# A change to a kernel

A Trainium2 kernel in Tile for eight cores. Each change is traced through the code before it is run; then its result is given, and at the end why.

## The inputs

From the reference program:

~~~python
D_MODEL = 2048
BATCH = 1
SEQ = 512
DEPTH = 2
GRID_W = 64
CTX_LEN = 256
D_MLSTM = D_MODEL // 2
N_MLSTM_HEADS = 4
MLSTM_HEAD_DIM = D_MLSTM // N_MLSTM_HEADS
MLSTM_CHUNK = 64
QK_CONV = 3
N_DIR = 2
D_POOL = D_MODEL - D_MLSTM
POOL_WINDOWS = (2, 4, 8, 16)
N_POOL_GROUPS = len(POOL_WINDOWS)
POOL_GROUP_DIM = D_POOL // N_POOL_GROUPS
N_GATE = 2 * N_DIR * N_MLSTM_HEADS
N_IN_EVEN = 5 * D_MLSTM + N_GATE + 2 * D_POOL
EVEN_SPLITS = (D_MLSTM, 2 * D_MLSTM, 3 * D_MLSTM, 4 * D_MLSTM, 5 * D_MLSTM,
               5 * D_MLSTM + N_GATE, 5 * D_MLSTM + N_GATE + D_POOL)
D_SGU = D_MODEL
N_SGU_HEADS = 8
SGU_HEAD_DIM = D_SGU // N_SGU_HEADS
SGU_CHUNK = 128
N_IN_ODD = 3 * D_SGU
N_EVEN = (DEPTH + 1) // 2
N_ODD = DEPTH // 2
DEEPNORM_ALPHA = (2.0 * DEPTH) ** 0.25
DEEPNORM_BETA = (8.0 * DEPTH) ** -0.25
LN_EPS = 1e-5
kernel_name = "hybrid_mlstm_pool_sgu_deepnorm_prefix"
_drawn_inputs = setup_float32
def setup_float32(seed: int = 0) -> dict:
    key = jax.random.key(0)
    ks = jax.random.split(key, 24)
    def nrm(k, shape, s):
        return jax.random.normal(k, shape, jnp.float32) * s
    d = D_MODEL
    fgate_base = jnp.linspace(3.0, 6.0, N_MLSTM_HEADS, dtype=jnp.float32)
    return {
        "x": nrm(ks[0], (BATCH, SEQ, d), 1.0),
        "c": nrm(ks[1], (BATCH, d), 1.0),
        "ctx": nrm(ks[2], (BATCH, CTX_LEN, d), 1.0),
        "c_ctx": nrm(ks[3], (d,), 1.0),
        "ada_w": nrm(ks[4], (DEPTH, d, 3 * d), 0.5 * d ** -0.5),
        "ada_b": nrm(ks[5], (DEPTH, 3 * d), 0.02),
        "post_ln_g": 1.0 + nrm(ks[6], (DEPTH, d), 0.05),
        "post_ln_b": nrm(ks[7], (DEPTH, d), 0.02),
        "w_in_even": nrm(ks[8], (N_EVEN, d, N_IN_EVEN), d ** -0.5),
        "conv_qk": nrm(ks[9], (N_EVEN, QK_CONV, 2 * D_MLSTM), QK_CONV ** -0.5),
        "b_igate": nrm(ks[10], (N_EVEN, N_DIR, N_MLSTM_HEADS), 0.1),
        "b_fgate": fgate_base + nrm(ks[11], (N_EVEN, N_DIR, N_MLSTM_HEADS), 0.1),
        "mh_norm_g": 1.0 + nrm(ks[12], (N_EVEN, D_MLSTM), 0.05),
        "pool_w": nrm(ks[13], (N_EVEN, N_POOL_GROUPS, POOL_GROUP_DIM, POOL_GROUP_DIM), POOL_GROUP_DIM ** -0.5),
        "pool_scale": 1.0 + nrm(ks[14], (N_EVEN, D_POOL), 0.1),
        "w_out_even": nrm(ks[15], (N_EVEN, D_MLSTM + D_POOL, d), DEEPNORM_BETA * (D_MLSTM + D_POOL) ** -0.5),
        "w_in_odd": nrm(ks[16], (N_ODD, d, N_IN_ODD), d ** -0.5),
        "sgu_ln_g": 1.0 + nrm(ks[17], (N_ODD, D_SGU), 0.05),
        "sgu_ln_b": nrm(ks[18], (N_ODD, D_SGU), 0.02),
        "w_sp": nrm(ks[19], (N_ODD, N_SGU_HEADS, SGU_CHUNK, SGU_CHUNK), SGU_CHUNK ** -0.5),
        "b_sp": 1.0 + nrm(ks[20], (N_ODD, N_SGU_HEADS, SGU_CHUNK), 0.1),
        "w_out_odd": nrm(ks[21], (N_ODD, D_SGU, d), DEEPNORM_BETA * D_SGU ** -0.5),
    }
def setup_float32(seed=0):
    import zlib
    import numpy as np
    out = dict(_drawn_inputs(seed))
    spreads = {}
    factors = {'ctx': 8.0,
     'c_ctx': 5.511,
     'ada_b': 5.491,
     'conv_qk': 127.835,
     'b_igate': 200.0,
     'b_fgate': 3.694,
     'mh_norm_g': 8.0,
     'pool_scale': 8.0,
     'sgu_ln_g': 8.0,
     'sgu_ln_b': 47.264,
     'b_sp': 7.679}
    for name, (base, spread) in spreads.items():
        noise = np.random.default_rng([zlib.crc32(name.encode()), seed]).standard_normal(out[name].shape)
        drawn = base * np.exp(spread * noise) if base else spread * noise
        out[name] = __import__('jax').numpy.asarray(drawn.astype(out[name].dtype))
    for name, factor in factors.items():
        out[name] = (out[name] * factor).astype(out[name].dtype)
    return out
def setup_inputs():
    return {k: jnp.asarray(v).astype(jnp.bfloat16) for k, v in setup_float32(0).items()}
~~~

## The kernel

This version passes the check below. Parts that the changes do not touch are left out, as marked.

~~~python
import math
import numpy as np
from concourse import bass, mybir
from concourse.kernels.custom_comms.operand import DstId, remote_transfer
from concourse.libnrt import (
    TRN2_NUM_CORES_PER_NODE as NODE,
    PhysicalAddress,
    get_dma_mask_from_physical,
    logical_to_physical_core_id,
)
BF = mybir.dt.bfloat16
F32 = mybir.dt.float32
# ... lines 13 to 15 left out
ALPHA = (2.0 * 2) ** 0.25
EPS = 1e-5
# ... lines 18 to 30 left out
def kernel(tc, ins, outs):
    nc = tc.nc
    P = 128
# ... lines 34 to 40 stand in the diff
    win_d = ins["w_in_even"][0].rearrange("(k p) n -> p k n", p=P)
    wod_d = ins["w_in_odd"][0].rearrange("(k p) n -> p k n", p=P)
    wout0_d = ins["w_out_even"][0].rearrange("(k p) n -> p k n", p=P)
    wout1_d = ins["w_out_odd"][0].rearrange("(k p) n -> p k n", p=P)
    sbp = tc.sbuf_pool(name="sb", bufs=1)
    psp = tc.psum_pool(name="ps", bufs=8)
    with sbp as sb, psp as ps, tc.manual_schedule(engines={mybir.EngineType.PE}):
        def T(shape, dt, name, **kw):
            return sb.tile(shape, dt, name=name, **kw)
        def bank(name, shape=None, dt=F32):
            return ps.tile(shape or [P, 512], dt, name=name, tag="b")
        xl = [T([P, 8, 512], BF, f"xl{j}") for j in range(2)]
        xc = T([P, 8, 2, 256], BF, "xc")
        qk_o = T([P, 1280], BF, "qk_o")
        r_o = T([P, 512], BF, "r_o")
        hs_o = T([P, 8], F32, "hs_o")
        yp_all = T([P, 8, 512], BF, "yp_all")
# ... lines 58 to 74 stand in the diff
        xs = T([P, 6, 256], BF, "xs")
        nc.scalar.dma_start(
            out=xs[:, 2:6, :], in_=x_d.rearrange("(a p) n -> p a n", p=P)[:, :, bass.ds(apid * 256, 256)]
        )
        nc.scalar.dma_start(
            out=xs[:, 0:2, :], in_=ctx_d.rearrange("(a p) n -> p a n", p=P)[:, :, bass.ds(apid * 256, 256)]
        )
        ada0 = T([P, 16, 2, 256], BF, "ada0", tag="W0")
        ada_v = ada_d.rearrange("l (k p) (s n) -> l p k s n", p=P, s=3)
# ... lines 84 to 89 left out
        adab_r = T([1, 2, 3, 256], BF, "adab_r")
# ... lines 91 to 96 left out
        bg_r = T([1, 2, 2, 4], BF, "bg_r")
# ... lines 98 to 100 left out
        wk, wq = wkq[:, 0, :, :], wkq[:, 1, :, :]
        wvug = T([P, 16, 260], BF, "wvug", tag="W3")
        woz = T([P, 16, 256], BF, "woz", tag="W4")
        wzp = T([P, 16, 128], BF, "wzp")
        wg = T([P, 16, 16], BF, "wg")
        ptab = T([P, P], F32, "ptab")
# ... lines 107 to 109 left out
        def load(out, in_, gate=None):
            if gate is not None:
                eng, d, s_ = gate
                if eng is nc.scalar:
                    eng.copy(d, s_)
                else:
                    eng.tensor_copy(d, s_)
            nc.sync.dma_start(out=out, in_=in_)
        def win(c0, n=128):
            return win_d[:, :, bass.ds(pid * 128 + c0, n)]
        load(wg[:], win_d[:, :, 5120:5136])
        load(wk, win(1024))
        idb = T([P, P], BF, "idb")
        idrev = T([P, 2 * P], F32, "idrev")
        ident, rev = idrev[:, :P], idrev[:, P:]
        nc.vector.memset(idb[:], 0.0)
        nc.vector.memset(idrev[:], 0.0)
        for t_, cm, base in ((idb[:], -1, 0), (ident, -1, 0), (rev, 1, -(P - 1))):
# ... lines 128 to 133 stand in the diff
        nc.gpsimd.memset(ones_p[:], 1.0)
        ones_f = T([P, P], F32, "ones_f")
# ... lines 136 to 154 left out
        vaug = T([P, 6, 130], BF, "vaug")
        nc.gpsimd.memset(vaug[:, :, 128:130], 2.0)
        lnln = T([P, 1], F32, "lnln")
# ... lines 158 to 160 left out
        sil = T([P, 16, 2], BF, "sil")
        nc.scalar.activation(sil[:].rearrange("p k s -> p s k"), cT_ps[:].rearrange("p (s k) -> p s k", s=2), ACT.Silu)
        cols = T([P, 16], F32, "cols")
        xT = T([P, 2, 768], BF, "xT", tag="xT")
        for j in range(2):
            tp = bank(f"xt{j}", [P, 768], BF)
# ... lines 167 to 170 left out
        for s in range(2):
            for j in range(2):
                pt = ps4[2 * s + j]
# ... lines 174 to 217 left out
        for i, nm in enumerate(("sgu_ln_g", "sgu_ln_b", "post_ln_g", "post_ln_b")):
# ... lines 219 to 222 left out
        with tc.collective(
            replica_groups=GROUPS, shared_outs=[t[:] for t in shared], sems=len(RECV)
        ) as cc:
            sem_of = dict(zip(RECV, cc.sems))
            def gather(name, dst, src, pattern):
                s = sem_of[name]
                inc = cc.remote_dma_broadcast_einops(dst, src, remote_sem=s, repeat=pattern)
                cc.wait_inc(s, inc, acquire=[dst])
            def to_partner(name, dst, src):
                s = sem_of[name]
                n = 0
                for arm in tc.SwitchCoreId([mybir.EngineType.Pool], n=4 * NODE):
                    me = arm.logical % 8
                    peer = arm.logical - me + (me ^ 1)
                    phys = logical_to_physical_core_id(peer, arm.node_id_4, trn_type="TRN2")
                    pa = PhysicalAddress.from_phys(phys)
                    mask = get_dma_mask_from_physical(arm.pa.phys, phys)
                    n = bin(mask).count("1")
                    assert n == 16
                    cc.remote_dma_fused([
                        remote_transfer(
                            dst_ids=[DstId(rid=pa.rid, pnc=pa.pnc)], dma_engine_mask=mask,
                            remote_sem=s.sem, src=src, dst=dst,
                        )
                    ])
                cc.wait_inc(s, n, acquire=[dst])
            gather("xl0", xl[0][:], xm_l[0][:], "R p f -> S p R f")
            gather("xl1", xl[1][:], xm_l[1][:], "R p f -> S p R f")
            gather("xc", xc[:], xm_c[:], "R p j f -> S p R j f")
            def kmm(out, lhsT_f, rhs_f, first=True, last=True, js=(0, 1)):
                ks = [(r, j) for j in js for r in range(8)]
                for i, (r, j) in enumerate(ks):
                    nc.tensor.matmul(
# ... lines 256 to 264 stand in the diff
                nc.scalar.activation(c1[:], src[:, 0:n], ACT.Copy, scale=cols[:, t0 + 1 : t0 + 2])
                nc.vector.scalar_tensor_tensor(
                    c1[:, 1:n], src[:, 0 : n - 1], cols[:, t0 : t0 + 1], c1[:, 1:n], mult, add
                )
                nc.vector.scalar_tensor_tensor(
# ... lines 270 to 297 stand in the diff
                nc.vector.tensor_copy(g2t[:, 0, p0 : p0 + 2, :], pt[:, :, c0 : c0 + 4 : 2])
                for b in range(2):
                    nc.vector.tensor_copy(g2t[:, 1, p1 + b, :], pt[:, 1 - b, c0 + 1 : c0 + 4 : 2])
            u_sb = T([P, 4, 128], BF, "u_sb")
            for a in range(2):
                pt = bank(f"ug{a}", [P, 2, 132])
# ... lines 304 to 308 left out
                put_gates(pt, 0, 2 + 2 * a, 4 - 2 * a)
                nc.scalar.copy(u_sb[:, 2 * a : 2 * a + 2, :], pt[:, :, 4:132])
            vc_ps = bank("vc_ps", [P, 2, 132])
            for b in range(2):
                kmm(vc_ps[:, b, :], lambda r, j: xc[:, r, j, b * 128 : b * 128 + 128],
                    lambda r, j: wvug[:, 2 * r + j, 0:132], last=False)
                nc.tensor.matmul(vc_ps[:, b, :], lhsT=ones_r[:], rhs=bg[:, 0:132], start=False, stop=True)
            put_gates(vc_ps, 128, 0, 0)
# ... lines 317 to 323 stand in the diff
                nc.vector.tensor_tensor_scan(
                    ex[:, d, 1:6], ones_f[:, 0:5], spl[:, d, 0:5], 0.0, mult, add
                )
            v_ps = bank("v_ps")
            def v_block(t):
                kmm(v_ps[:, t * 128 : t * 128 + 128], lambda r, j: xl[j][:, r, t * 128 : t * 128 + 128],
                    lambda r, j: wvug[:, 2 * r + j, 0:128])
# ... lines 331 to 337 stand in the diff
                                 start=True, stop=True)
            r_s = T([P, 512], BF, "r_s")
            nc.scalar.copy(r_s[:], rt_ps[:])
            to_partner("r", r_o[:], r_s[:])
            v_block(2)
            nf_ps = bank("nf_ps", [P, 2, 6])
# ... lines 344 to 385 left out
            mc_ps = bank("mc_ps", [P, 2, 12])
            for d in range(2):
                nc.tensor.matmul(mc_ps[:, d, :], lhsT=(m12 if d == 0 else m12r)[:], rhs=ident[0:12, 0:12], start=True, stop=True)
# ... lines 389 to 396 stand in the diff
            for s in range(6):
                for d in range(2):
# ... lines 399 to 415 left out
                    pf[d][s] = w
            g3 = vaug[0:1, 2, 0:1]
            adag0 = T([P, 16, 256], BF, "adag0", tag="W5")
# ... lines 419 to 424 stand in the diff
            nc.vector.scalar_tensor_tensor(gzp[:], tzp[:], 1.0, zp_ps[:], add, mult)
            c2_ps = bank("c2_ps", [P, 10], BF)
            nc.tensor.transpose(c2_ps[:], rows2[:], idb[0:10, 0:10])
            nc.vector.tensor_copy(cols[:, 6:16], c2_ps[:])
            hcols = T([P, 2], F32, "hcols")
            nc.vector.tensor_scalar(hcols[:], cols[:, 6:8], 0.5, None, mult)
            yp_ps = bank("yp_ps")
            nc.tensor.matmul(yp_ps[:], lhsT=pw[:, 0, :], rhs=r_s[:], start=True, stop=False)
            nc.tensor.matmul(yp_ps[:], lhsT=pw[:, 1, :], rhs=r_o[:], start=False, stop=True)
# ... lines 434 to 439 stand in the diff
                pt = bank(f"oz{t}", [P, 256])
                kmm(pt[:], lambda r, j: xl[j][:, r, t * 128 : t * 128 + 128], lambda r, j: woz[:, 2 * r + j, :])
                nc.scalar.activation(th_o[:, t, :], pt[:, 0:128], ACT.Tanh, scale=0.5)
                tz = T([P, 128], BF, "tz", tag="tz", bufs=2)
                nc.scalar.activation(tz[:], pt[:, 128:256], ACT.Tanh, scale=0.5)
                nc.vector.scalar_tensor_tensor(gz[:, t, :], tz[:], 1.0, pt[:, 128:256], add, mult)
            def s_block(s):
                sp = bank(f"s{s}")
                nc.tensor.matmul(sp[:], lhsT=qk[:, 512 + s * 128 : 640 + s * 128], rhs=qk[:, 0:512], start=True, stop=False)
                nc.tensor.matmul(sp[:], lhsT=qk_o[:, 512 + s * 128 : 640 + s * 128], rhs=qk_o[:, 0:512], start=False, stop=True)
                for d in range(2):
                    lo, hi = rng[d, s]
                    nc.vector.tensor_tensor(pf[d][s][:, lo:hi], sp[:, lo:hi], pf[d][s][:, lo:hi], mult)
# ... lines 453 to 457 left out
            s_block(3)
            oz_block(2)
# ... lines 460 to 526 stand in the diff
                    nc.tensor.matmul(cps[:, j : j + 1], lhsT=adab_r[:, l, 2, j * 128 : j * 128 + 128], rhs=ones_r[:, 0:1],
                                     start=True, stop=False)
                    for k in range(16):
# ... lines 530 to 536 stand in the diff
                                     rhs=ident, start=True, stop=True)
                g = T([P, 256], F32, f"gate_s{nm}")
# ... lines 539 to 589 stand in the diff
                    nc.tensor.matmul(op[t][:], lhsT=yp_all[:, r, t * 128 : t * 128 + 128], rhs=wout0[:, 8 + r, :],
                                     start=r == 0, stop=False)
            op_p(0)
# ... lines 593 to 716 stand in the diff
~~~

## The check

Each version is built for the chip and then run in the instruction-level simulator with its race detector on. The run must end, and the outputs must be finite and agree with the reference within bounds. A version can fail by a data race, a semaphore race, a deadlock, NaN or inf, wrong values, a read of memory that it has not written, or a refusal by the build. The simulator fills memory that was never written with NaN and refuses most reads of bytes that still belong to an earlier tile. Tile gives a tile its slot at its first write; tiles of one tag take their slots in the order in which the code first writes them, while other ready work may be reordered; a deadlock over slots is found when the kernel is built.

## Change 1, to the kernel above

~~~diff
--- before.py
+++ after.py
@@ -34,7 +34,6 @@
     mult, add, sub = ALU.mult, ALU.add, ALU.subtract
     pid = nc.sync.partition_id()
     apid = nc.scalar.partition_id()
-    vpid = nc.vector.partition_id()
     pooltab_d = nc.inline_tensor(_pool_tables(), name="pooltab")
     x_d, ctx_d = ins["x"][0], ins["ctx"][0]
     ada_d = ins["ada_w"]
@@ -58,17 +57,19 @@
         ym_b = T([P, 2, 8, 256], BF, "ym_b")
         s0_all = [T([P, 8, 4], F32, f"s0_all{h}") for h in range(2)]
         sv_all = [T([P, 8, 4], F32, f"sv_all{h}") for h in range(2)]
-        s1_all = [T([P, 8, 4], F32, f"s1_all{h}") for h in range(2)]
+        s1_all = [T([P, 8, 2], F32, f"s1_all{t}") for t in range(4)]
         shared = [*xl, xc, qk_o, r_o, hs_o, yp_all, ym_b, *s0_all, *sv_all, *s1_all]
         ym_all = [ym_b[:, h, :, :] for h in range(2)]
-        x1_all = [t[:].rearrange("p r (j f) -> p r j f", j=2) for t in xl]
-        y1_all = [
-            yp_all[:].rearrange("p r (j f) -> p r j f", j=2),
-            ym_b[:].rearrange("p h r f -> p (h r f)").rearrange("p (r j f) -> p r j f", r=8, j=2),
+        def by_tile(ap):
+            return ap.rearrange("p (b r j f) -> p b r j f", b=2, r=8, j=2)
+        x1_all = [by_tile(t[:].rearrange("p r f -> p (r f)")) for t in xl]
+        y1_all = [by_tile(yp_all[:].rearrange("p r f -> p (r f)")), by_tile(ym_b[:].rearrange("p h r f -> p (h r f)"))]
+        fin_all = [
+            b_.rearrange("p (b r n) -> p b r n", b=2, r=8)
+            for b_ in (xc[:].rearrange("p r j f -> p (r j f)"), xl[0][:].rearrange("p r f -> p (r f)"))
         ]
-        fin_all = [xc[:], xl[0][:].rearrange("p r (j f) -> p r j f", j=2)]
-        RECV = ("xl0", "xl1", "xc", "qk", "r", "hs", "yp", "ym0", "ym1", "s00", "s01", "x10", "x11",
-                "sv0", "sv1", "y10", "y11", "s10", "s11", "fin0", "fin1")
+        RECV = ("xl0", "xl1", "xc", "qk", "r", "hs", "yp", "ym0", "ym1", "s00", "s01", "sv0", "sv1",
+                *(f"{n}{t}" for n in ("x1", "y1", "s1", "fin") for t in range(4)))
         crow = T([32, P], BF, "crow")
         nc.sync.dma_start(out=crow[0:16, :], in_=ins["c"][0].rearrange("(k p) -> k p", p=P))
         nc.sync.dma_start(out=crow[16:32, :], in_=ins["c_ctx"].rearrange("(k p) -> k p", p=P))
@@ -128,6 +129,8 @@
             nc.gpsimd.affine_select(
                 out=t_, in_=t_, pattern=[[1, P]], compare_op=ALU.not_equal, fill=1.0, base=base, channel_multiplier=cm
             )
+        bg = T([1, 260], BF, "bg")
+        nc.vector.memset(bg[:], 0.0)
         ones_r = T([1, P], BF, "ones_r")
         nc.vector.memset(ones_r[:], 1.0)
         ones_p = T([P, P], BF, "ones_p")
@@ -256,9 +259,7 @@
                         out, lhsT=lhsT_f(r, j), rhs=rhs_f(r, j),
                         start=first and i == 0, stop=last and i == len(ks) - 1,
                     )
-            k_ps, q_ps = bank("k_ps"), bank("q_ps")
-            for pt, w in ((k_ps, wk), (q_ps, wq)):
-                kmm(pt[:], lambda r, j: w[:, 2 * r + j, :], lambda r, j: xl[j][:, r, :])
+            k_ps, kc_ps, q_ps = bank("k_ps"), bank("kc_ps"), bank("q_ps")
             qk = T([P, 1280], BF, "qk")
             def conv_silu(dst, src, n, t0):
                 c1 = T([P, n], F32, "cv", tag=f"cv{n}", bufs=2)
@@ -270,28 +271,27 @@
                     c1[:, 0 : n - 1], src[:, 1:n], cols[:, t0 + 2 : t0 + 3], c1[:, 0 : n - 1], mult, add
                 )
                 nc.scalar.activation(dst, c1[:], ACT.Silu)
+            kmm(k_ps[:], lambda r, j: wk[:, 2 * r + j, :], lambda r, j: xl[j][:, r, :])
             conv_silu(qk[:, 768:1280], k_ps, 512, 3)
-            conv_silu(qk[:, 0:512], q_ps, 512, 0)
-            kc_ps = bank("kc_ps")
             kmm(kc_ps[:, 0:256], lambda r, j: wk[:, 2 * r + j, :], lambda r, j: xc[:, r, j, :])
             conv_silu(qk[:, 512:768], kc_ps, 256, 3)
+            kmm(q_ps[:], lambda r, j: wq[:, 2 * r + j, :], lambda r, j: xl[j][:, r, :])
+            conv_silu(qk[:, 0:512], q_ps, 512, 0)
+            to_partner("qk", qk_o[:], qk[:])
             g2 = qk[0:1, 512:513]
             load(wzp[:], win(6160), (nc.scalar, wzp[0:1, 0, 0:1], g2))
             load(woz[:, :, 0:128], win(3072), (nc.scalar, woz[0:1, 0, 0:1], g2))
             load(woz[:, :, 128:256], win(4096), (nc.scalar, woz[0:1, 0, 128:129], g2))
             to_partner("qk", qk_o[:], qk[:])
-            for k2 in range(1):
-                nc.vector.tensor_copy(
-                    wvug[:, :, 128:132],
-                    wg[:].rearrange("p k (j h) -> p k j h", h=4)[:, :, :, bass.ds(vpid // 2, 1)].rearrange(
-                        "p k j o -> p k (j o)"
-                    ),
-                )
-            bg = T([1, 260], BF, "bg")
-            nc.vector.memset(bg[:], 0.0)
-            nc.vector.tensor_copy(
+            nc.scalar.copy(
+                wvug[:, :, 128:132],
+                wg[:].rearrange("p k (j h) -> p k j h", h=4)[:, :, :, bass.ds(apid // 2, 1)].rearrange(
+                    "p k j o -> p k (j o)"
+                ),
+            )
+            nc.scalar.copy(
                 bg[:, 128:132],
-                bg_r[:].rearrange("p a b h -> p (a b) h")[:, :, bass.ds(vpid // 2, 1)].rearrange("p j o -> p (j o)"),
+                bg_r[:].rearrange("p a b h -> p (a b) h")[:, :, bass.ds(apid // 2, 1)].rearrange("p j o -> p (j o)"),
             )
             g2t = T([P, 2, 6, 2], F32, "g2t")
             def put_gates(pt, c0, p0, p1):
@@ -317,7 +317,7 @@
             nc.scalar.copy(vaug[:, 0:2, 0:128], vc_ps[:, :, 0:128])
             spl = T([P, 2, 6], F32, "spl")
             warm = T([1, 2], F32, "warm")
-            nc.scalar.activation(warm[:, 0:1], qk[0:1, 512:513], ACT.Softplus)
+            nc.scalar.activation(warm[:, 0:1], qk[0:1, 0:1], ACT.Softplus)
             nc.scalar.activation(spl[:], g2t[:, :, :, 1], ACT.Softplus, scale=-1.0)
             nc.scalar.activation(warm[:, 1:2], spl[0:1, 0, 0:1], ACT.Exp, scale=-1.0)
             for d in range(2):
@@ -331,7 +331,7 @@
             v_block(0)
             v_block(1)
             ptab_b = T([P, P], BF, "ptab_b")
-            nc.gpsimd.tensor_copy(ptab_b[:], ptab[:])
+            nc.vector.tensor_copy(ptab_b[:], ptab[:])
             rt_ps = bank("rt_ps")
             for t in range(4):
                 nc.tensor.matmul(rt_ps[:, t * 128 : t * 128 + 128], lhsT=u_sb[:, t, :], rhs=ptab_b[:],
@@ -389,8 +389,9 @@
             fa = T([P, 2, 4], F32, "fa")
             for d in range(2):
                 nc.vector.tensor_tensor(fa[:, d, :], nf[:, d, 2:6], mc_ps[:, d, 6 * d + 2 : 6 * d + 6], sub)
-            flp = T([P, 2, 4], F32, "flp")
-            nc.scalar.activation(flp[:], fa[:], ACT.Exp, bias=lnln[:])
+            flp = T([P, 4, 2], F32, "flp")
+            nc.scalar.activation(flp[:, :, 0], fa[:, 0, :], ACT.Exp, bias=lnln[:])
+            nc.scalar.activation(flp[:, :, 1], fa[:, 1, ::-1], ACT.Exp, bias=lnln[:])
             zp_part(12, 16)
             pf = [[None] * 6, [None] * 6]
             rng = {}
@@ -419,6 +420,18 @@
             load(adag0[:], ada_v[0, :, :, 2, bass.ds(pid * 256, 256)], (nc.scalar, adag0[0:1, 0, 0:1], g3))
             wout0 = T([P, 16, 256], BF, "wout0")
             load(wout0[:], wout0_d[:, :, bass.ds(pid * 256, 256)], (nc.scalar, wout0[0:1, 0, 0:1], g3))
+            ada1 = T([P, 16, 2, 256], BF, "ada1", tag="W0")
+            for q in range(2):
+                load(ada1[:, :, q, :], ada_v[1, :, :, q, bass.ds(pid * 256, 256)], (nc.scalar, ada1[0:1, 0, q, 0:1], g3))
+            wsp = T([P, P], BF, "wsp")
+            nc.sync.dma_start(out=wsp[:], in_=ins["w_sp"][0][bass.ds(pid, 1), :, :].rearrange("o p n -> p (o n)"))
+            bsp_r = T([1, P], BF, "bsp_r")
+            nc.sync.dma_start(out=bsp_r[:], in_=ins["b_sp"][0][bass.ds(pid, 1), :])
+            pln = T([P, 4, 256], BF, "pln")
+            for i, (nm, l) in enumerate((("post_ln_g", 0), ("post_ln_b", 0), ("post_ln_g", 1), ("post_ln_b", 1))):
+                nc.sync.dma_start(
+                    out=pln[:, i, :], in_=ins[nm][l, bass.ds(pid * 256, 256)].partition_broadcast(P)
+                )
             tzp = T([P, 512], BF, "tzp")
             nc.scalar.activation(tzp[:], zp_ps[:], ACT.Tanh, scale=0.5)
             gzp = T([P, 512], F32, "gzp", tag="gzp")
@@ -434,6 +447,13 @@
             yp = T([P, 512], BF, "yp")
             nc.vector.scalar_tensor_tensor(yp[:], yp_ps[:], hcols[:, 1:2], gzp[:], mult, mult)
             gather("yp", yp_all[:], yp[:], "R p f -> S p R f")
+            g5 = yp[0:1, 0:1]
+            wod = wod_d.rearrange("p k (b n) -> p k b n", b=3)
+            wodv = T([P, 16, 256], BF, "wodv", tag="W2")
+            wodu = T([P, 16, 256], BF, "wodu", tag="W3")
+            wodz = T([P, 16, 256], BF, "wodz", tag="W4")
+            load(wodv[:], wod[:, :, 1, bass.ds(pid * 256, 256)], (nc.vector, wodv[0:1, 0, 0:1], g5))
+            load(wodu[:], wod[:, :, 0, bass.ds(pid * 256, 256)], (nc.vector, wodu[0:1, 0, 0:1], g5))
             th_o = T([P, 4, 128], BF, "th_o")
             gz = T([P, 4, 128], BF, "gz")
             def oz_block(t):
@@ -460,67 +480,61 @@
             s_block(4)
             s_block(5)
             oz_block(3)
-            g4 = gz[0:1, 0, 0:1]
-            ada1 = T([P, 16, 2, 256], BF, "ada1", tag="W0")
-            for s in range(2):
-                load(ada1[:, :, s, :], ada_v[1, :, :, s, bass.ds(pid * 256, 256)], (nc.vector, ada1[0:1, 0, s, 0:1], g4))
-            wsp = T([P, P], BF, "wsp")
-            nc.sync.dma_start(out=wsp[:], in_=ins["w_sp"][0][bass.ds(pid, 1), :, :].rearrange("o p n -> p (o n)"))
-            bsp_r = T([1, P], BF, "bsp_r")
-            nc.sync.dma_start(out=bsp_r[:], in_=ins["b_sp"][0][bass.ds(pid, 1), :])
-            pln = T([P, 4, 256], BF, "pln")
-            for i, (nm, l) in enumerate((("post_ln_g", 0), ("post_ln_b", 0), ("post_ln_g", 1), ("post_ln_b", 1))):
-                nc.sync.dma_start(
-                    out=pln[:, i, :], in_=ins[nm][l, bass.ds(pid * 256, 256)].partition_broadcast(P)
-                )
-            g5 = gz[0:1, 1, 0:1]
-            wod = wod_d.rearrange("p k (b n) -> p k b n", b=3)
-            wodv = T([P, 16, 256], BF, "wodv", tag="W2")
-            load(wodv[:], wod[:, :, 1, bass.ds(pid * 256, 256)], (nc.vector, wodv[0:1, 0, 0:1], g5))
+            ms_all = tc.manual_schedule(engines={
+                mybir.EngineType.Activation, mybir.EngineType.DVE, mybir.EngineType.Pool})
+            ms_all.__enter__()
             hs = T([P, 4, 2], F32, "hs")
             h2 = T([P, 4, 128], F32, "h2", tag="h2")
             junk = T([P, 256], BF, "junk", bufs=2)
-            for t in range(4):
-                pv = [bank(f"pv{t}{d}", [P, 129]) for d in range(2)]
+            hf = T([P, 4, 128], F32, "hf")
+            pvs, rdens = [], []
+            def pv_block(t):
+                pv = bank(f"pv{t}", [P, 2, 129])
                 for d in range(2):
                     ss = [0, 1] + ([2 + i for i in range(t + 1)] if d == 0 else [2 + i for i in range(t, 4)])
                     for i, s in enumerate(ss):
-                        nc.tensor.matmul(pv[d][:], lhsT=pf[d][s][:, t * 128 : t * 128 + 128], rhs=vaug[:, s, 0:129],
+                        nc.tensor.matmul(pv[:, d, :], lhsT=pf[d][s][:, t * 128 : t * 128 + 128], rhs=vaug[:, s, 0:129],
                                          start=i == 0, stop=i == len(ss) - 1)
+                dq = T([P, 2], F32, "dq", tag="dq", bufs=2)
+                nc.vector.tensor_copy(dq[:], pv[:, :, 128])
                 den = T([P, 2], F32, "den", tag="den", bufs=2)
-                for d in range(2):
-                    dq = T([P, 1], F32, "dq", tag="dq", bufs=2)
-                    nc.vector.tensor_copy(dq[:], pv[d][:, 128:129])
-                    nc.vector.scalar_tensor_tensor(den[:, d : d + 1], dq[:], -1.0, dq[:], mult, ALU.max)
-                for d in range(2):
-                    pl = t if d == 0 else 3 - t
-                    nc.vector.tensor_tensor(den[:, d : d + 1], den[:, d : d + 1], flp[:, d, pl : pl + 1], ALU.max)
-                rden = T([P, 2], F32, "rden", tag="rden", bufs=2)
+                nc.vector.scalar_tensor_tensor(den[:], dq[:], -1.0, dq[:], mult, ALU.max)
+                nc.vector.tensor_tensor(den[:], den[:], flp[:, t, :], ALU.max)
+                rden = T([P, 2], F32, f"rden{t}")
                 nc.vector.reciprocal(rden[:], den[:])
-                hf = T([P, 128], F32, "hf", tag="hf", bufs=2)
-                nc.scalar.activation(hf[:], pv[0][:, 0:128], ACT.Copy, scale=rden[:, 0:1])
-                nc.vector.scalar_tensor_tensor(hf[:], pv[1][:, 0:128], rden[:, 1:2], hf[:], mult, add)
-                nc.vector.scalar_tensor_tensor(h2[:, t, :], th_o[:, t, :], 1.0, hf[:], add, mult,
+                nc.scalar.activation(hf[:, t, :], pv[:, 0, 0:128], ACT.Copy, scale=rden[:, 0:1])
+                pvs.append(pv)
+                rdens.append(rden)
+            def pv_join(t):
+                nc.vector.scalar_tensor_tensor(hf[:, t, :], pvs[t][:, 1, 0:128], rdens[t][:, 1:2], hf[:, t, :], mult, add)
+                nc.vector.scalar_tensor_tensor(h2[:, t, :], th_o[:, t, :], 1.0, hf[:, t, :], add, mult,
                                                accum_out=hs[:, t, 0:1])
                 nc.scalar.activation(junk[:, 0:128], h2[:, t, :], ACT.Square, accum_out=hs[:, t, 1:2])
+            pv_block(0)
+            pv_block(1)
+            pv_join(0)
+            pv_block(2)
+            pv_join(1)
+            pv_block(3)
+            pv_join(2)
+            pv_join(3)
             to_partner("hs", hs_o[:], hs[:].rearrange("p a b -> p (a b)"))
-            def mean_rstd(tot, n, cnt, nm):
+            def stats(tot, n, cnt, nm):
                 mu = T([P, n], F32, f"mu_{nm}")
                 nc.vector.tensor_scalar(mu[:], tot[:, :, 0], 1.0 / cnt, None, mult)
                 ms = T([P, n], F32, f"ms_{nm}")
                 nc.vector.tensor_tensor(ms[:], mu[:], mu[:], mult)
                 ve = T([P, n], F32, f"ve_{nm}")
-                nc.vector.tensor_scalar(ve[:], tot[:, :, 1], 1.0 / cnt, EPS, mult, add)
-                nc.vector.tensor_tensor(ve[:], ve[:], ms[:], sub)
-                nc.vector.tensor_scalar(ve[:], ve[:], EPS, None, ALU.max)
+                nc.vector.scalar_tensor_tensor(ve[:], tot[:, :, 1], 1.0 / cnt, ms[:], mult, sub)
+                nc.vector.tensor_scalar(ve[:], ve[:], 0.0, EPS, ALU.max, add)
                 rs = T([P, n], F32, f"rs_{nm}")
                 nc.gpsimd.tensor_tensor(rs[:], ve[:], mhalf[:, 0:n], ALU.pow)
                 return mu, rs
-            htot = T([P, 4, 2], F32, "htot")
-            nc.vector.tensor_tensor(
-                htot[:].rearrange("p a b -> p (a b)"), hs[:].rearrange("p a b -> p (a b)"), hs_o[:], add
-            )
-            hmu, hrs = mean_rstd(htot, 4, 256.0, "h")
+            def allsum(dst, src_all):
+                nc.vector.tensor_reduce(
+                    dst[:].rearrange("p a b -> p (a b)"), src_all[:].rearrange("p r f -> p f r"),
+                    axis=mybir.AxisListType.X, op=add,
+                )
             def gate_row(ada_t, l, nm):
                 cps = bank(f"gc{nm}", [P, 2])
                 for j in range(2):
@@ -530,7 +544,7 @@
                         nc.tensor.matmul(cps[:, j : j + 1], lhsT=ada_t[:, k, j * 128 : j * 128 + 128],
                                          rhs=sil[:, k, 0:1], start=False, stop=k == 15)
                 cg = T([P, 2], F32, f"cg{nm}")
-                nc.vector.tensor_copy(cg[:], cps[:])
+                nc.scalar.copy(cg[:], cps[:])
                 pt = bank(f"gate{nm}", [P, 256])
                 for j in range(2):
                     nc.tensor.matmul(pt[:, j * 128 : j * 128 + 128], lhsT=cg[:, j : j + 1].to_broadcast([P, P]),
@@ -539,51 +553,29 @@
                 nc.scalar.copy(g[:], pt[:])
                 return g
             gate0 = gate_row(adag0, 0, "0")
-            m1 = []
-            for s in range(2):
-                for j in range(2):
-                    pt = bank(f"ada1_{s}{j}", [P, 1])
-                    nc.tensor.matmul(pt[:], lhsT=adab_r[:, 1, s, j * 128 : j * 128 + 128], rhs=ones_r[:, 0:1],
-                                     start=True, stop=False)
-                    for k in range(16):
-                        nc.tensor.matmul(pt[:], lhsT=ada1[:, k, s, j * 128 : j * 128 + 128], rhs=sil[:, k, 0:1],
-                                         start=False, stop=k == 15)
-                    m1.append(pt)
-            acol1 = T([P, 2], F32, "acol1")
-            bcol1 = T([P, 2], F32, "bcol1")
-            for j in range(2):
-                sc1 = T([P, 1], F32, f"sc1_{j}")
-                nc.vector.tensor_scalar(sc1[:], m1[2 + j][:], 1.0, None, add)
-                nc.vector.tensor_tensor(acol1[:, j : j + 1], sc1[:], cols[:, 12 + j : 13 + j], mult)
-                nc.vector.tensor_tensor(bcol1[:, j : j + 1], sc1[:], cols[:, 14 + j : 15 + j], mult)
-                nc.vector.tensor_tensor(bcol1[:, j : j + 1], bcol1[:, j : j + 1], m1[j][:], add)
-            aplg = T([P, 2, 256], F32, "aplg")
-            nc.gpsimd.tensor_scalar(aplg[:], pln[:, 0:2, :], ALPHA, 0.0, mult, add)
             wt_ps = bank("wt_ps", [P, P], BF)
             nc.tensor.transpose(wt_ps[:], wsp[:], idb[:])
             wspT = T([P, P], BF, "wspT")
             nc.scalar.copy(wspT[:], wt_ps[:])
-            rw_ps = bank("rw_ps", [P, 2, P])
-            nc.tensor.matmul(rw_ps[:, 0, :], lhsT=ones_p[:], rhs=wspT[:], start=True, stop=True)
-            nc.tensor.matmul(rw_ps[:, 1, :], lhsT=ones_r[:], rhs=bsp_r[:], start=True, stop=True)
-            bspb = T([P, P], F32, "bspb")
-            nc.scalar.copy(bspb[:], rw_ps[:, 1, :])
-            rr = T([P, 2, P], F32, "rr")
-            for j in range(2):
-                nc.vector.scalar_tensor_tensor(rr[:, j, :], rw_ps[:, 0, :], cols[:, 10 + j : 11 + j], bspb[:], mult, add)
-            ax1 = [T([P, 2, 256], F32, f"ax1_{h}", tag=("h2", "gzp")[h]) for h in range(2)]
+            htot = T([P, 4, 2], F32, "htot")
+            nc.vector.tensor_tensor(
+                htot[:].rearrange("p a b -> p (a b)"), hs[:].rearrange("p a b -> p (a b)"), hs_o[:], add
+            )
+            hmu, hrs = stats(htot, 4, 256.0, "h")
+            hd = T([P, 4, 128], F32, "hd")
+            for t in range(4):
+                nc.vector.scalar_tensor_tensor(hd[:, t, :], h2[:, t, :], hmu[:, t : t + 1], gz[:, t, :], sub, mult)
             def ym_half(hh):
                 ym_ps = bank(f"ymT{hh}", [P, 256], BF)
                 for b in range(2):
                     t = 2 * hh + b
-                    hn = T([P, 128], F32, "hn", tag="hn", bufs=2)
-                    nc.vector.tensor_scalar(hn[:], h2[:, t, :], hmu[:, t : t + 1], hrs[:, t : t + 1], sub, mult)
                     ym = T([P, 128], BF, "ym", tag="ym", bufs=2)
-                    nc.vector.tensor_tensor(ym[:], hn[:], gz[:, t, :], mult)
+                    nc.vector.tensor_scalar(ym[:], hd[:, t, :], hrs[:, t : t + 1], None, mult)
                     nc.tensor.transpose(ym_ps[:, b * 128 : b * 128 + 128], ym[:], idb[:])
                 ymT = T([P, 256], BF, f"ymT_s{hh}")
                 nc.scalar.activation(ymT[:], ym_ps[:], ACT.Copy, scale=hcols[:, 0:1])
                 gather(f"ym{hh}", ym_all[hh], ymT[:], "R p f -> S p R f")
+                return ymT
             op = [bank(f"op{t}", [P, 256]) for t in range(4)]
             def op_p(t):
                 for r in range(8):
@@ -593,124 +585,175 @@
             op_p(1)
             ym_half(0)
             op_p(2)
-            ym_half(1)
+            ymT = ym_half(1)
             op_p(3)
-            g7 = hrs[0:1, 0:1]
-            wodu = T([P, 16, 256], BF, "wodu", tag="W3")
-            wodz = T([P, 16, 256], BF, "wodz", tag="W4")
-            load(wodz[:], wod[:, :, 2, bass.ds(pid * 256, 256)], (nc.vector, wodz[0:1, 0, 0:1], g7))
-            load(wodu[:], wod[:, :, 0, bass.ds(pid * 256, 256)], (nc.vector, wodu[0:1, 0, 0:1], g7))
+            load(wodz[:], wod[:, :, 2, bass.ds(pid * 256, 256)], (nc.scalar, wodz[0:1, 0, 0:1], ymT[0:1, 0:1]))
             def resid(o_ps, gate, res, scale, z, st):
                 t1 = T([P, 256], F32, "t1", tag="t1", bufs=2)
                 nc.vector.tensor_tensor(t1[:], o_ps, gate[:], mult)
                 nc.vector.scalar_tensor_tensor(z, res, scale, t1[:], mult, add, accum_out=st[:, 0:1])
                 jk = T([P, 256], BF, "jk", tag="jk", bufs=2)
                 nc.scalar.activation(jk[:], z, ACT.Square, accum_out=st[:, 1:2])
-            def allsum(dst, src_all):
-                nc.vector.tensor_reduce(
-                    dst[:].rearrange("p a b -> p (a b)"), src_all[:].rearrange("p r f -> p f r"),
-                    axis=mybir.AxisListType.X, op=add,
-                )
             zzs = [T([P, 2, 256], F32, f"zz{h}", tag="cv512", bufs=2) for h in range(2)]
             st0 = [T([P, 2, 2], F32, f"st0_{h}") for h in range(2)]
-            xhs, x1ms = [None] * 2, [None] * 2
-            def op_m(hh):
-                for b in range(2):
-                    t = 2 * hh + b
-                    for r in range(8):
-                        nc.tensor.matmul(op[t][:], lhsT=ym_all[hh][:, r, b * 128 : b * 128 + 128], rhs=wout0[:, r, :],
-                                         start=False, stop=r == 7)
-                    resid(op[t][:], gate0, xs[:, 2 + t, :], ALPHA, zzs[hh][:, b, :], st0[hh][:, b, :])
-                gather(f"s0{hh}", s0_all[hh][:], st0[hh][:].rearrange("p a b -> p (a b)"), "R p f -> S p R f")
-            def x1_half(hh):
+            ax1 = [T([P, 2, 256], F32, f"ax1_{h}", tag=("h2", "gzp")[h]) for h in range(2)]
+            def op_m(t):
+                hh, b = divmod(t, 2)
+                for r in range(8):
+                    nc.tensor.matmul(op[t][:], lhsT=ym_all[hh][:, r, b * 128 : b * 128 + 128], rhs=wout0[:, r, :],
+                                     start=False, stop=r == 7)
+                resid(op[t][:], gate0, xs[:, 2 + t, :], ALPHA, zzs[hh][:, b, :], st0[hh][:, b, :])
+                if b == 1:
+                    gather(f"s0{hh}", s0_all[hh][:], st0[hh][:].rearrange("p a b -> p (a b)"), "R p f -> S p R f")
+            def ln0(hh):
                 tot = T([P, 2, 2], F32, f"tot0_{hh}")
                 allsum(tot, s0_all[hh])
-                mu, rs = mean_rstd(tot, 2, 2048.0, f"l0{hh}")
+                mu, rs = stats(tot, 2, 2048.0, f"l0{hh}")
                 xh = T([P, 2, 256], BF, f"xh{hh}")
                 for b in range(2):
                     nc.vector.tensor_scalar(xh[:, b, :], zzs[hh][:, b, :], mu[:, b : b + 1], rs[:, b : b + 1], sub, mult)
-                x1m = T([P, 2, 256], BF, f"x1m{hh}")
+                return xh
+            def x1_send(xh, t):
+                b = t % 2
+                tp = bank(f"x1t{t}", [P, 2, 128], BF)
+                x1m = T([P, 2, 128], BF, f"x1m{t}")
                 for j in range(2):
-                    tp = bank(f"x1t{hh}{j}", [P, 256], BF)
-                    for b in range(2):
-                        nc.tensor.transpose(tp[:, b * 128 : b * 128 + 128], xh[:, b, j * 128 : j * 128 + 128], idb[:])
-                    nc.scalar.activation(x1m[:, j, :], tp[:], ACT.Identity, scale=acol1[:, j : j + 1], bias=bcol1[:, j : j + 1])
-                gather(f"x1{hh}", x1_all[hh], x1m[:], "R p j f -> S p R j f")
-                for b in range(2):
-                    nc.gpsimd.tensor_tensor(ax1[hh][:, b, :], xh[:, b, :], aplg[:, 0, :], mult)
-                    nc.gpsimd.tensor_tensor(ax1[hh][:, b, :], ax1[hh][:, b, :], aplg[:, 1, :], add)
+                    nc.tensor.transpose(tp[:, j, :], xh[:, b, j * 128 : j * 128 + 128], idb[:])
+                for j in range(2):
+                    nc.scalar.activation(x1m[:, j, :], tp[:, j, :], ACT.Identity, scale=acol1[:, j : j + 1], bias=bcol1[:, j : j + 1])
+                gather(f"x1{t}", x1_all[t // 2][:, b], x1m[:], "R p j f -> S p R j f")
                 return x1m
             op_m(0)
             op_m(1)
-            x1m = x1_half(0)
-            x1m = x1_half(1)
-            g6 = x1m[0:1, 0, 0:1]
+            op_m(2)
+            m1 = []
+            for s in range(2):
+                pt = bank(f"ada1_{s}", [P, 2])
+                for j in range(2):
+                    nc.tensor.matmul(pt[:, j : j + 1], lhsT=adab_r[:, 1, s, j * 128 : j * 128 + 128], rhs=ones_r[:, 0:1],
+                                     start=True, stop=False)
+                    if s == 1:
+                        nc.tensor.matmul(pt[:, j : j + 1], lhsT=ones_r[:], rhs=ones_r[:, 0:1], start=False, stop=False)
+                    for k in range(16):
+                        nc.tensor.matmul(pt[:, j : j + 1], lhsT=ada1[:, k, s, j * 128 : j * 128 + 128],
+                                         rhs=sil[:, k, 0:1], start=False, stop=k == 15)
+                m1.append(pt)
+            acol1 = T([P, 2], F32, "acol1")
+            bcol1 = T([P, 2], F32, "bcol1")
+            nc.vector.tensor_tensor(acol1[:], m1[1][:], cols[:, 12:14], mult)
+            nc.vector.tensor_tensor(bcol1[:], m1[1][:], cols[:, 14:16], mult)
+            nc.vector.tensor_tensor(bcol1[:], bcol1[:], m1[0][:], add)
+            aplg = T([P, 2, 256], F32, "aplg")
+            nc.gpsimd.tensor_scalar(aplg[:], pln[:, 0:2, :], ALPHA, 0.0, mult, add)
+            xh = ln0(0)
+            x1_send(xh, 0)
+            x1_send(xh, 1)
+            op_m(3)
+            xh1 = ln0(1)
+            x1_send(xh1, 2)
+            x1m = x1_send(xh1, 3)
+            for t in range(4):
+                b = t % 2
+                nc.gpsimd.tensor_tensor(ax1[t // 2][:, b, :], (xh, xh1)[t // 2][:, b, :], aplg[:, 0, :], mult)
+                nc.gpsimd.tensor_tensor(ax1[t // 2][:, b, :], ax1[t // 2][:, b, :], aplg[:, 1, :], add)
             adag1 = T([P, 16, 256], BF, "adag1", tag="W5")
-            load(adag1[:], ada_v[1, :, :, 2, bass.ds(pid * 256, 256)], (nc.vector, adag1[0:1, 0, 0:1], g6))
+            load(adag1[:], ada_v[1, :, :, 2, bass.ds(pid * 256, 256)], (nc.scalar, adag1[0:1, 0, 0:1], x1m[0:1, 0, 0:1]))
             wout1 = T([P, 16, 256], BF, "wout1", tag="W0")
-            load(wout1[:], wout1_d[:, :, bass.ds(pid * 256, 256)], (nc.vector, wout1[0:1, 0, 0:1], g6))
-            gate1 = gate_row(adag1, 1, "1")
+            load(wout1[:], wout1_d[:, :, bass.ds(pid * 256, 256)], (nc.scalar, wout1[0:1, 0, 0:1], x1m[0:1, 0, 0:1]))
+            rw_ps = bank("rw_ps", [P, 2, P])
+            nc.tensor.matmul(rw_ps[:, 0, :], lhsT=ones_p[:], rhs=wspT[:], start=True, stop=True)
+            nc.tensor.matmul(rw_ps[:, 1, :], lhsT=ones_r[:], rhs=bsp_r[:], start=True, stop=True)
+            bspb = T([P, P], F32, "bspb")
+            nc.scalar.copy(bspb[:], rw_ps[:, 1, :])
+            rr = T([P, 2, P], F32, "rr")
+            for j in range(2):
+                nc.vector.scalar_tensor_tensor(rr[:, j, :], rw_ps[:, 0, :], cols[:, 10 + j : 11 + j], bspb[:], mult, add)
             def kmm1(out, lhsT_f, rhs_f):
-                for i, (r, j) in enumerate([(r, j) for j in range(2) for r in range(8)]):
+                for i, (r, j) in enumerate([(r, j) for r in range(8) for j in range(2)]):
                     nc.tensor.matmul(out, lhsT=lhsT_f(r, j), rhs=rhs_f(r, j), start=i == 0, stop=i == 15)
-            for hh in range(2):
-                X = x1_all[hh]
-                v_sb = T([P, 2, 256], F32, f"v_sb{hh}", tag=f"G{hh}")
-                sv = T([P, 2, 2], F32, f"sv{hh}")
-                for b in range(2):
-                    vp = bank(f"v1_{hh}{b}", [P, 256])
-                    kmm1(vp[:], lambda r, j: X[:, r, j, b * 128 : b * 128 + 128], lambda r, j: wodv[:, 2 * r + j, :])
-                    nc.scalar.activation(v_sb[:, b, :], vp[:], ACT.Copy, accum_out=sv[:, b, 0:1])
-                    nc.scalar.activation(junk[:], vp[:], ACT.Square, accum_out=sv[:, b, 1:2])
-                gather(f"sv{hh}", sv_all[hh][:], sv[:].rearrange("p a b -> p (a b)"), "R p f -> S p R f")
+            v_sb = [T([P, 2, 256], F32, f"v_sb{h}", tag=f"G{h}") for h in range(2)]
+            sv = [T([P, 2, 2], F32, f"sv{h}") for h in range(2)]
+            for t in range(4):
+                hh, b = divmod(t, 2)
+                vp = bank(f"v1_{t}", [P, 256])
+                kmm1(vp[:], lambda r, j: x1_all[hh][:, b, r, j, :], lambda r, j: wodv[:, 2 * r + j, :])
+                nc.scalar.activation(v_sb[hh][:, b, :], vp[:], ACT.Copy, accum_out=sv[hh][:, b, 0:1])
+                nc.scalar.activation(junk[:], vp[:], ACT.Square, accum_out=sv[hh][:, b, 1:2])
+                if b == 1:
+                    gather(f"sv{hh}", sv_all[hh][:], sv[hh][:].rearrange("p a b -> p (a b)"), "R p f -> S p R f")
+            vhs = [None] * 2
+            def ln_v(hh):
                 tot = T([P, 2, 2], F32, f"totv_{hh}")
                 allsum(tot, sv_all[hh])
-                mu, rs = mean_rstd(tot, 2, 2048.0, f"v{hh}")
+                mu, rs = stats(tot, 2, 2048.0, f"v{hh}")
                 vh = T([P, 2, 256], BF, f"vh{hh}")
                 for b in range(2):
-                    nc.vector.tensor_scalar(vh[:, b, :], v_sb[:, b, :], mu[:, b : b + 1], rs[:, b : b + 1], sub, mult)
-                y1 = T([P, 2, 256], BF, f"y1_{hh}")
-                for j in range(2):
-                    zp_ = bank(f"z1_{hh}{j}", [P, 256])
-                    kmm1(zp_[:], lambda r, jj: wodz[:, 2 * r + jj, j * 128 : j * 128 + 128], lambda r, jj: X[:, r, jj, :])
-                    sz = T([P, 256], F32, "sz", tag="sz", bufs=2)
-                    nc.scalar.activation(sz[:], zp_[:], ACT.Silu)
-                    up_ = bank(f"u1_{hh}{j}", [P, 256])
-                    kmm1(up_[:], lambda r, jj: wodu[:, 2 * r + jj, j * 128 : j * 128 + 128], lambda r, jj: X[:, r, jj, :])
-                    uz = T([P, 256], F32, "uz", tag="uz", bufs=2)
-                    nc.vector.tensor_tensor(uz[:], up_[:], sz[:], mult)
-                    sp_ = bank(f"sp_{hh}{j}", [P, 2, 128])
-                    for b in range(2):
-                        nc.tensor.matmul(sp_[:, b, :], lhsT=vh[:, b, j * 128 : j * 128 + 128], rhs=wspT[:], start=True, stop=True)
-                    s1 = T([P, 2, 128], F32, "s1", tag="s1", bufs=2)
-                    for b in range(2):
-                        nc.vector.scalar_tensor_tensor(s1[:, b, :], sp_[:, b, :], cols[:, 8 + j : 9 + j], rr[:, j, :], mult, add)
-                    nc.vector.tensor_tensor(y1[:, j, :], s1[:].rearrange("p a b -> p (a b)"), uz[:], mult)
-                gather(f"y1{hh}", y1_all[hh], y1[:], "R p j f -> S p R j f")
-            out_v = outs[0][0]
-            for hh in range(2):
-                Y = y1_all[hh]
-                st = T([P, 2, 2], F32, f"st1_{hh}")
-                z2 = T([P, 2, 256], F32, f"z2_{hh}", tag=f"G{2 + hh}")
+                    nc.vector.tensor_scalar(vh[:, b, :], v_sb[hh][:, b, :], mu[:, b : b + 1], rs[:, b : b + 1], sub, mult)
+                vhs[hh] = vh
+            def zu(hh, j):
+                X = x1_all[hh]
+                zp_ = bank(f"z1_{hh}{j}", [P, 2, 128])
+                kmm1(zp_[:], lambda r, jj: wodz[:, 2 * r + jj, j * 128 : j * 128 + 128], lambda r, jj: X[:, :, r, jj, :])
+                sz = T([P, 2, 128], F32, "sz", tag="sz", bufs=2)
+                nc.scalar.activation(sz[:], zp_[:], ACT.Silu)
+                up_ = bank(f"u1_{hh}{j}", [P, 2, 128])
+                kmm1(up_[:], lambda r, jj: wodu[:, 2 * r + jj, j * 128 : j * 128 + 128], lambda r, jj: X[:, :, r, jj, :])
+                uz = T([P, 2, 128], F32, f"uz{j}")
+                nc.vector.tensor_tensor(uz[:], up_[:], sz[:], mult)
+                return uz
+            def mix(hh, uzs):
+                sps = []
+                for b in range(2):
+                    sp_ = bank(f"sp_{hh}{b}", [P, 2, 128])
+                    for j in range(2):
+                        nc.tensor.matmul(sp_[:, j, :], lhsT=vhs[hh][:, b, j * 128 : j * 128 + 128], rhs=wspT[:], start=True, stop=True)
+                    sps.append(sp_)
                 for b in range(2):
                     t = 2 * hh + b
-                    o1 = bank(f"o1_{t}", [P, 256])
-                    kmm1(o1[:], lambda r, j: Y[:, r, j, b * 128 : b * 128 + 128], lambda r, j: wout1[:, 2 * r + j, :])
-                    resid(o1[:], gate1, ax1[hh][:, b, :], 1.0, z2[:, b, :], st[:, b, :])
-                gather(f"s1{hh}", s1_all[hh][:], st[:].rearrange("p a b -> p (a b)"), "R p f -> S p R f")
-                tot = T([P, 2, 2], F32, f"tot1_{hh}")
-                allsum(tot, s1_all[hh])
-                mu, rs = mean_rstd(tot, 2, 2048.0, f"l1{hh}")
-                fo = T([P, 2, 256], BF, f"fo{hh}")
-                for b in range(2):
-                    xh2 = T([P, 256], F32, "xh2", tag="xh2", bufs=2)
-                    nc.vector.tensor_scalar(xh2[:], z2[:, b, :], mu[:, b : b + 1], rs[:, b : b + 1], sub, mult)
-                    nc.vector.tensor_tensor(xh2[:], xh2[:], pln[:, 2, :], mult)
-                    nc.vector.tensor_tensor(fo[:, b, :], xh2[:], pln[:, 3, :], add)
-                gather(f"fin{hh}", fin_all[hh], fo[:], "R p a f -> S p R a f")
-                for b in range(2):
-                    t = 2 * hh + b
-                    nc.sync.dma_start(
-                        out=out_v[t * 128 : t * 128 + 128, :].rearrange("p (r n) -> p r n", r=8),
-                        in_=fin_all[hh][:, :, b, :],
-                    )
+                    s1 = T([P, 2, 128], F32, "s1", tag="s1", bufs=2)
+                    y1 = T([P, 2, 128], BF, f"y1_{t}")
+                    for j in range(2):
+                        nc.vector.scalar_tensor_tensor(s1[:, j, :], sps[b][:, j, :], cols[:, 8 + j : 9 + j], rr[:, j, :], mult, add)
+                        nc.vector.tensor_tensor(y1[:, j, :], s1[:, j, :], uzs[j][:, b, :], mult)
+                    gather(f"y1{t}", y1_all[hh][:, b], y1[:], "R p j f -> S p R j f")
+            ln_v(0)
+            uzs = [zu(0, 0), zu(0, 1)]
+            mix(0, uzs)
+            gate1 = gate_row(adag1, 1, "1")
+            ln_v(1)
+            uzs = [zu(1, 0), zu(1, 1)]
+            mix(1, uzs)
+            out_v = outs[0][0]
+            z2 = [T([P, 256], F32, f"z2_{t}", tag=f"G{2 + t // 2}{t % 2}") for t in range(4)]
+            st1 = [T([P, 1, 2], F32, f"st1_{t}") for t in range(4)]
+            def o1(t):
+                hh, b = divmod(t, 2)
+                o_ = bank(f"o1_{t}", [P, 256])
+                kmm1(o_[:], lambda r, j: y1_all[hh][:, b, r, j, :], lambda r, j: wout1[:, 2 * r + j, :])
+                resid(o_[:], gate1, ax1[hh][:, b, :], 1.0, z2[t][:], st1[t][:, 0, :])
+                gather(f"s1{t}", s1_all[t][:], st1[t][:].rearrange("p a b -> p (a b)"), "R p f -> S p R f")
+                nc.vector.tensor_tensor(z2[t][:], z2[t][:], pln[:, 2, :], mult)
+            def ln1(t):
+                hh, b = divmod(t, 2)
+                tot = T([P, 1, 2], F32, f"tot1_{t}")
+                allsum(tot, s1_all[t])
+                mu, rs = stats(tot, 1, 2048.0, f"l1{t}")
+                nm = T([P, 1], F32, f"nm{t}")
+                nc.vector.scalar_tensor_tensor(nm[:], mu[:], -1.0, rs[:], mult, mult)
+                w = T([P, 256], F32, "w_ln", tag="w_ln", bufs=2)
+                nc.vector.scalar_tensor_tensor(w[:], pln[:, 2, :], nm[:], pln[:, 3, :], mult, add)
+                fo = T([P, 256], BF, f"fo{t}")
+                nc.vector.scalar_tensor_tensor(fo[:], z2[t][:], rs[:], w[:], mult, add)
+                gather(f"fin{t}", fin_all[hh][:, b], fo[:], "R p n -> S p R n")
+                nc.sync.dma_start(
+                    out=out_v[t * 128 : t * 128 + 128, :].rearrange("p (r n) -> p r n", r=8), in_=fin_all[hh][:, b]
+                )
+            o1(0)
+            o1(1)
+            ln1(0)
+            o1(2)
+            ln1(1)
+            o1(3)
+            ln1(2)
+            ln1(3)
+            ms_all.__exit__(None, None, None)
~~~

### Trace

1. Hunks in order.
   - `vpid` is dropped.
   - `s1_all` goes from 2 tiles of `[P, 8, 4]` to 4 of `[P, 8, 2]`. `x1_all`, `y1_all` and `fin_all` become by-tile views of `xl`, `yp_all`, `ym_b` and `xc`. `RECV` gets new names.
   - The `bg` memset moves up.
   - `k_ps, kc_ps, q_ps` are reordered. A `to_partner("qk", ...)` is added after the q convolution. The gate-column copies move to ScalarE.
   - `warm` reads another `qk` element, and `ptab_b` is copied on VectorE.
   - `flp` is transposed to `[P, 4, 2]`.
   - The loads of `ada1`, `wsp`, `bsp_r`, `pln`, `wodv` and `wodu` move up (tags W0, W2, W3).
   - `pv` is packed two directions to a bank. A manual schedule for ACT, DVE and Pool begins. Statistics and `m1` are rewritten.
   - The second layer works per 128-row tile (`x1`, `y1`, `s1`, `fin`).

2. Semaphore names. The old `RECV` has 21 entries. The new one has 13 (`xl0` to `sv1`) plus 4×4 = 29, all distinct: `s00`, `s01` against `s10` to `s13`. `sems=len(RECV)` follows. All of `x1{t}`, `y1{t}`, `s1{t}` and `fin{t}` are in the list, each gathered once. The names close.

3. The views. `xl[h]` flattened has 8·512 = 4096 elements, and by-tile is 2·8·2·128 = 4096. `xc` is 8·2·256 = 4096, and `fin` is 2·8·256 = 4096. A tile slice `x1_all[0][:, 0]` is `[P, 8, 2, 128]` and the source `x1m` is `[P, 2, 128]`, which matches "R p j f -> S p R j f". The sizes close.

4. Are receive buffers reused while another core still reads them?
   - `x1` tile 0 overwrites `xl[0]`. Its sender has `allsum(tot, s0_all[0])` before it, which needs `s00` from every core. Each core's `s00` follows its `op_m(0)`, behind its `oz_block`s on PE, and the Trainium skill says MATMULs complete in program order.
   - `y12` overwrites half of `ym_b`. Its sender needs `x12` from all, which follows `op_m(3)` on each core.
   - `fin2` goes to `xl[0]` after `s12` from all, and so after `zu(0, ...)`.
   All three close through a gather that every core must have entered.

5. The `qk` exchange. The new text reads
   `conv_silu(qk[:, 0:512], q_ps, 512, 0)`, then the added `to_partner("qk", qk_o[:], qk[:])`, then `g2`, three `load`s, then the unchanged context line `to_partner("qk", qk_o[:], qk[:])`. No minus sign stands on the second one. So is `qk` sent twice?
   `to_partner` does `s = sem_of[name]`, issues a `remote_dma_fused` with `remote_sem=s.sem`, asserts `n == 16`, and calls `cc.wait_inc(s, n, acquire=[dst])`. Both calls resolve to the same semaphore and the same `qk_o`. The old code called it once. So each core now receives two transfers, 32 increments in all, on one semaphore, and has two waits of 16 increments each.

6. Counts by hand. Let A and B be partners, and take `wait_inc` as counting on, first to 16 and then to 32. A sends S1 and later S2 to B, each as 16 engine completions.
   B's first wait is for 16. Does anything hold S2's increments back until B has passed that wait?
   - Between S1 and S2 on A stand the `g2` copies and loads, which do not involve B.
   - A's own first wait concerns B's S1 arriving at A. Even if A's queue stops there, that shows B issued its send, not that B's wait saw A's S1 complete.
   - Both sends only read `qk`, so a read-after-read gives no edge between them.
   Nothing printed closes this. With, for example, 12 of S1's engines done and 4 increments from S2 arrived, the value is 16 and B's first wait passes while four shares of S1 are missing.

7. Does same-engine order rescue it? Both transfers use the same mask. The Trainium skill says two DMAs in flight sharing one semaphore can fill each other's count, that one semaphore per in-flight slot is needed, and that the 16 engines finish independently. Per engine a later increment lands after earlier writes, but engine 0 may post S1 and S2 before engine 15 posts S1. So the first wait can be met by different increments.

8. The same pair as a data hazard. S1 and S2 both write B's `qk_o`, with no completion wait by the sender between them. The bytes are equal, so a value error is unlikely. The writes are a second unordered pair, though, and could be reported as a data race instead. `s_block` reads `qk_o` through the last acquire, whose target of 32 needs every completion, so that read alone is covered.

9. Remaining places.
   - `bg`: memset on VectorE, then `nc.scalar.copy` of `bg[:, 128:132]`. Tile orders them. `apid` belongs to ScalarE, the engine that now uses it.
   - `flp[:, t, 1]` takes `fa[:, 1, 3 - t]` through `::-1`, as the old `pl = 3 - t` did.
   - `pv` is `[P, 2, 129]` fp32 = 1032 bytes, one bank. Direction 0 is finished before direction 1 starts, so the cleared bits hurt nothing.
   - `m1[1]` gains 1 from a ones-by-ones matmul, which replaces the added 1.0. `bcol1` takes one PSUM input per instruction.
   - `ln1`: z·g·rs + (b − mu·rs·g) equals the old form. In `stats`, max(var, 0) + EPS is the same formula except near zero.

10. Slots. PE writes pv0 to pv3, `gc0`, `gate0`, `wt_ps`, `op0`, `op1`, `ymT0`, `op2`, `ymT1`, `op3`. The fifth to eighth find free banks. `op1` onwards reuse banks that `pv_join` and the small copies release, and these stand earlier on DVE and ACT. `op_m(0)` to `op_m(2)` free three before `x1_send`. W0 (`ada0` then `ada1` then `wout1`) and W3 (`wvug` then `wodu`) are written after their last readers in the visible order. No cycle shows. The SBUF total cannot be formed, because allocations are left out.

11. Weighing. The doubled `to_partner("qk", ...)` is the one fault found, and it comes early. Two transfers of 16 increments feed one semaphore with no order against the first 16-count wait, on every core. The forecast is a semaphore race; a report of the overlapping writes to `qk_o` as a data race is the nearest alternative.

Verdict before the run: it fails with a semaphore race (chance of passing: 12 in 100).

### Result

The version failed with a data race.

~~~text
concourse.bass_interp.WorkerRaceCondition: Worker process crashed during simulation: 1 (exit code 1), 2 (exit code 1), 3 (exit code 1), 4 (exit code 1), 5 (exit code 1), 6 (exit code 1), 7 (exit code 1), 8 (exit code 1)
Worker 1 raised bass_rust.RaceCondition: Multi-core race on qk_o_109: prior op issued by core 1, current op issued by core 1 (detected on core 0)
WRITE(qk_o_109) without proper synchronization with prior op WRITE(qk_o_109) that updates collective_3_88 to 16, but this WRITE only waited on collective_3_88 >= 0.
Prior Instruction I-401 :  PL RemoteDMAHostgenTriggerAnt wait:S[monotonic_255]>=R[Pool_monotonic_255_cnt] out=[dt.bfloat16@qk_o_109_set:[[1280, 128], [1, 1280]]] in=[dt.bfloat16@qk_331_set:[[1280, 128], [1, 1280]]] local_sem_update=SyncUpdate(sync_type='semaphore', id=130, ant_name='DMAHOSTGEN0_88', update_mode='sem-add-imm', update_value=16, update_reg=None) dma_engine_masks=[65535] alu_ops=[0] n_srcs=[1] n_dsts=[1] dst_core_ids=[4] dst_routing_ids=[0] dst_write_sems=[104] dst_write_sem_names=['collective_3_88'] src_core_ids=[256] src_read_sems=[256] src_read_sem_names=['']  layer=timed_kerne [cut]
Current Instruction I-921 :  PL RemoteDMAHostgenTriggerAnt wait:S[monotonic_255]>=R[Pool_monotonic_255_cnt] out=[dt.bfloat16@qk_o_109_set:[[1280, 128], [1, 1280]]] in=[dt.bfloat16@qk_331_set:[[1280, 128], [1, 1280]]] local_sem_update=SyncUpdate(sync_type='semaphore', id=143, ant_name='DMAHOSTGEN1_88', update_mode='sem-add-imm', update_value=16, update_reg=None) dma_engine_masks=[65535] alu_ops=[0] n_srcs=[1] n_dsts=[1] dst_core_ids=[4] dst_routing_ids=[0] dst_write_sems=[104] dst_write_sem_names=['collective_3_88'] src_core_ids=[256] src_read_sems=[256] src_read_sem_names=['']  layer=timed_ker [cut]
Prior Instruction Traceback:
File "kernel.py", line 280, in kernel
to_partner("qk", qk_o[:], qk[:])
File "kernel.py", line 245, in to_partner
cc.remote_dma_fused([
~~~

## Trying a fix

Steps 5 and 8 found it. I-401 (line 280) and I-921 are core 1's two writes of `qk_o_109`; I-921 "only waited on collective_3_88 >= 0", while I-401 brings it to 16. The repair keeps one send, the early one the change added, and drops the leftover.

~~~diff
--- before.py
+++ after.py
@@ -283,5 +283,4 @@
             load(woz[:, :, 0:128], win(3072), (nc.scalar, woz[0:1, 0, 0:1], g2))
             load(woz[:, :, 128:256], win(4096), (nc.scalar, woz[0:1, 0, 128:129], g2))
-            to_partner("qk", qk_o[:], qk[:])
             nc.scalar.copy(
                 wvug[:, :, 128:132],
~~~

With one send, `qk_o` has one remote write and its semaphore gains 16 in all, so the readers in `s_block` wait for exactly that transfer. All three parts of `qk` are written before the kept call. No space or count grows. What remains is a fault hidden behind this early stop, in the manual order of three engines or in the reuse of `xl`, `xc` and `ym_b` by tile; steps 2, 3 and 10 hold, so passing is likely. Chance of passing: 83 in 100.

The patched version passed the check.

The run confirms that one send and one count of 16 pass; it was not run on a chip. This cures the fault: the second write is gone, and no order was added. Nothing is given up, since the early send that the change placed before `g2` and the loads stays. The whole program ran to its end, so the later faults that the forecast allowed for did not show. No other printed exchange is doubled.

## Why change 1 failed

The rule, which the message states for I-401 and I-921, is that a second instruction's write to the same remote bytes must be ordered behind the first write's completion count. `cc.wait_inc(s, n, acquire=[dst])` executes nothing and holds no engine; it delays this core's later uses of `qk_o`, not the second send, so it gives the sender no such order. Before the change one call, and so one write, needed none.

On a chip only the checker objects: both transfers copy the same finished `qk`, so the bytes in `qk_o` are equal in either order, and the reads in `s_block` come after the announced 32, which needs every completion of both. No printed line shows harm there; a chip run is not run.

The trace in hindsight. Steps 5 to 8 found the doubled call, but step 11 ranked the semaphore race first. Step 6, "B's first wait passes while four shares of S1 are missing", and step 7 assumed without checking that each `wait_inc` is an instruction that stops at 16. It only declares a count, and nothing printed reads `qk_o` between the two calls. The first printed readers are in `s_block`, which step 8 itself placed behind 32. That left the write pair of step 8 as the one open hazard; its "could be reported as a data race instead" was the right answer, treated as the alternative. Listing the consumers of `qk_o` would have shown it.

Step 4's opening for `x1` holds, but the case that step 6 allows for, a queue that "stops there", cannot arise from a count that executes nothing. Step 9's "except near zero" is wrong: the old max(var + EPS, EPS) equals max(var, 0) + EPS everywhere, up to rounding. In step 10 the slot sequence was only sketched, not closed; the run of the patched version ended without a deadlock. The patched version lacks the second count as well as the second write.

To carry over. When a change moves a send earlier, check that the old call is gone: a second transfer into the same remote bytes needs an order behind the first one's completion, and the declared count, `wait_inc`, gives the sender none here.
